# A change to a kernel

A Trainium2 kernel in Tile. Each change is traced through the code before it is run; then its result is given, and at the end why.

## The inputs

From the reference program:

~~~python
D_MODEL = 2048
BATCH = 1
SEQ = 128
DEPTH = 1
DEC_BATCH = 1
DEC_SEQ = 512
PAST_LEN = 128
GRID_W = 64
MIX_W = D_MODEL
GROUP_W = MIX_W // 4
POOL_WINDOWS = (2, 4, 8, 16)
POOL_CH = GROUP_W // len(POOL_WINDOWS)
LRU_W = GROUP_W
LRU_BLOCKS = 8
LRU_BLOCK_W = LRU_W // LRU_BLOCKS
LRU_CONV = 4
LRU_C = 8.0
CM_W = GROUP_W
CM_CONV = 31
NA_HEADS = 8
NA_HEAD_DIM = GROUP_W // NA_HEADS
NA_KH = 8
NA_KW = 16
Q_BLOCK = 128
D_FF = ((8 * D_MODEL // 3 + 255) // 256) * 256
N_MOD = 6
P_POOL = 0
P_LRU_X = P_POOL + GROUP_W
P_LRU_G = P_LRU_X + LRU_W
P_CM = P_LRU_G + LRU_W
P_QKV = P_CM + 2 * CM_W
D_IN = P_QKV + 3 * GROUP_W
EPS = 1e-6
NEG_INF = -1e30
kernel_name = 'hybrid_pool_lru_conv_natten_prefix_step'
~~~

The reference program's inputs, by name, type and shape:

~~~text
x_prompt: float32 [1, 128, 2048]
x_sample: float32 [1, 512, 2048]
cache_k: float32 [1, 1, 128, 8, 64]
cache_v: float32 [1, 1, 128, 8, 64]
state_lru: float32 [1, 1, 2, 512]
c: float32 [1, 2048]
c_ctx: float32 [2048]
w_ada: float32 [1, 2048, 12288]
b_ada: float32 [1, 12288]
g_pre_mix: float32 [1, 2048]
g_post_mix: float32 [1, 2048]
g_pre_ffn: float32 [1, 2048]
g_post_ffn: float32 [1, 2048]
w_in: float32 [1, 2048, 4096]
pool_w: float32 [1, 4, 128, 128]
pool_scale: float32 [1, 512]
lru_conv_w: float32 [1, 4, 512]
lru_conv_b: float32 [1, 512]
lru_gate_w: float32 [1, 2, 2, 8, 64, 64]
lru_gate_b: float32 [1, 2, 2, 512]
lru_lambda: float32 [1, 2, 512]
cm_dw_w: float32 [1, 31, 512]
cm_dw_b: float32 [1, 512]
cm_ln_g: float32 [1, 512]
cm_ln_b: float32 [1, 512]
cm_pw_w: float32 [1, 512, 512]
cm_pw_b: float32 [1, 512]
na_rpb: float32 [1, 8, 15, 31]
w_out: float32 [1, 2048, 2048]
ffn_w1: float32 [1, 2048, 5632]
ffn_w3: float32 [1, 2048, 5632]
ffn_w2: float32 [1, 5632, 2048]
~~~

## The kernel

This version passes the check below. Parts that the changes do not touch are left out, as marked.

~~~python
from contextlib import ExitStack
import concourse.bass as bass
import concourse.tile as tile
from concourse import mybir
from concourse._compat import with_exitstack
F32 = mybir.dt.float32
F32R = mybir.dt.float32r
AF = mybir.ActivationFunctionType
ALU = mybir.AluOpType
AX = mybir.AxisListType
P = 128
D = 2048
TP = 128
TS = 512
T = TP + TS
NT = T // P
KD = D // P
KH = 4
NFF = 44
TH = T // 2
KP = KD // 2
CHUNKS = (8, 8, 8, 8, 8, 4)
NC = len(CHUNKS)
XA = 384
EPS = 1e-6
GW = 64
WINDOWS = (2, 4, 8, 16)
SEQS = ((0, TP), (TP, TS))
V_GPM, V_GPF, V_PS, V_LCW, V_LCB, V_LGB, V_LAM, V_H0 = 0, 16, 32, 36, 52, 56, 72, 80
V_DWW, V_DWB, V_LNG, V_LNB, V_PWB, V_BADA = 88, 212, 216, 220, 224, 228
NV = 228 + 96
def f32(ap):
    return ap.bitcast(F32)
class Stream:
    def __init__(self, nc, pools, part_pools):
        self.nc, self.pools, self.part_pools = nc, pools, part_pools
        self.items, self.pieces = [], []
        self.loaded = self.cut = self.at = 0
        self.ahead = 0
        self.out = {k: 0 for k in pools}
        self.part_out = [0] * len(part_pools)
        self.raw, self.parts = {}, {}
    def add(self, src, dims, split, where="raw"):
        j = len(self.items)
        self.items.append((src, dims, split, where))
        self.pieces += [(j, 0), (j, 1)] if split else [(j, None)]
    @staticmethod
    def size(dims):
        n = 1
        for x in dims:
            n *= x
        return n
    def view(self, t, dims):
        v = t[:, 0:self.size(dims)]
        if len(dims) == 2:
            v = v.rearrange("p (a b) -> p a b", a=dims[0])
        if len(dims) == 3:
            v = v.rearrange("p (a b c) -> p a b c", a=dims[0], b=dims[1])
        return v
    def load(self):
        while self.loaded < len(self.items):
            src, dims, split, where = self.items[self.loaded]
            pool, most = self.pools[where]
            if self.out[where] >= most:
                return
            t = pool().tile([P, 1024], F32, tag="raw", name=f"raw{self.loaded}")
            self.nc.sync.dma_start(out=self.view(t, dims), in_=src)
            self.raw[self.loaded] = t
            self.out[where] += 1
            self.loaded += 1
    def cut_ahead(self, upto):
        while self.cut <= upto and self.cut < len(self.pieces):
            j, half = self.pieces[self.cut]
            if j >= self.loaded:
                return
            src, dims, split, where = self.items[j]
            if split:
                free = [i for i, (pool, most) in enumerate(self.part_pools) if self.part_out[i] < most]
                if not free:
                    return
                i = free[0]
                pool = self.part_pools[i][0]()
                n = self.size(dims) // 2
                t = self.raw[j][:, half * n:half * n + n]
                hi = pool.tile([P, 512], F32R, tag="hi", name=f"hi{self.cut}")
                lo = pool.tile([P, 512], F32R, tag="lo", name=f"lo{self.cut}")
                self.nc.scalar.copy(hi[:, 0:n], t)
                self.nc.vector.tensor_tensor(out=lo[:, 0:n], in0=t, in1=f32(hi[:, 0:n]), op=ALU.subtract)
                self.parts[self.cut] = (hi, lo, i)
                self.part_out[i] += 1
                if half:
                    self.raw.pop(j)
                    self.out[where] -= 1
            self.cut += 1
# ... lines 95 to 107 left out
        j, half = self.pieces[i]
        src, dims, split, where = self.items[j]
# ... lines 110 to 115 left out
def backbone(ctx: ExitStack, tc: tile.TileContext, a, outs):
    nc = tc.nc
    y_all, o_k, o_v, o_st = outs
    pool = lambda name, bufs=1, **kw: ctx.enter_context(tc.tile_pool(name=name, bufs=bufs, **kw))
# ... lines 120 to 122 left out
    rawp = wctx.enter_context(tc.tile_pool(name="rawp", bufs=4))
    partp = wctx.enter_context(tc.tile_pool(name="partp", bufs=4))
    rowp = wctx.enter_context(tc.tile_pool(name="rowp", bufs=2))
    wsctx, ractx = ExitStack(), ExitStack()
    wslots = wsctx.enter_context(tc.tile_pool(name="wslots", bufs=8, side="right"))
    rap = ractx.enter_context(tc.tile_pool(name="rap", bufs=1, side="right"))
    ps = pool("ps", 8, space=bass.MemoryType.PSUM)
    dram = pool("dram", 1, space=bass.MemoryType.DRAM)
    def bank(name):
        return ps.tile([P, 512], F32, tag="b", name=name)
    def mm(out, lhsT, rhs, start, stop):
        nc.tensor.matmul(out=out, lhsT=lhsT, rhs=rhs, start=start, stop=stop)
    vec = const.tile([P, NV], F32, name="vec")
    cst = const.tile([P, P + 96], F32, name="cst")
    ident = cst[:, 0:P]
    ones = const.tile([P, 1], F32, name="ones")
    eps = const.tile([P, 1], F32, name="eps")
    cs = const.tile([P, KD, 32], F32, name="cs")
    S1 = const.tile([P, KD, 2], F32, name="S1")
    H1 = const.tile([P, KD, 2], F32, name="H1")
    S2 = const.tile([P, KD, 2], F32, name="S2")
    H2 = const.tile([P, KD, 2], F32, name="H2")
    gm1 = const.tile([P, 512], F32, name="gm1")
    gm2 = const.tile([P, 512], F32, name="gm2")
    lc = const.tile([P, 2, 8], F32, name="lc")
    sm = const.tile([P, 8, 8], F32, name="sm")
    ssq = const.tile([P, NT, 8], F32, name="ssq")
    mask = cst[:, P:P + 96].rearrange("p (t j) -> p t j", t=3)
    HALF = (slice(0, XA), slice(XA, T))
    RG = [[(rap.tile([P, 4, XA], F32R, name=f"RA{w}{k}") if h == 0 else
            wslots.tile([P, 4, T - XA], F32R, tag="w", name=f"RB{w}{k}")) for k in range(KD // 4)]
# ... lines 154 to 157 left out
    def split_r(k, t):
        for h, s in enumerate(HALF):
            nc.scalar.copy(Rh[k][h], t[:, s])
    def low_r(k, t):
        for h, s in enumerate(HALF):
            nc.vector.tensor_tensor(out=Rl[k][h], in0=t[:, s], in1=f32(Rh[k][h]), op=ALU.subtract)
    pools = {"row": rowp}
    def scope(name, bufs=1, **kw):
        c = ExitStack()
        return c.enter_context(tc.tile_pool(name=name, bufs=bufs, **kw)), c
    def small(name):
        return smallp.tile([P, 1], F32, tag="r", name=name, bufs=12)
    def rsqrt_steps(r, v, t):
        nc.scalar.activation(out=r, in_=v, func=AF.Sqrt)
        nc.vector.reciprocal(out=r, in_=r)
        yield
        nc.vector.tensor_tensor(out=t, in0=v, in1=r, op=ALU.mult)
        nc.vector.tensor_tensor(out=t, in0=t, in1=r, op=ALU.mult)
        yield
        nc.vector.tensor_scalar(out=t, in0=t, scalar1=-0.5, scalar2=1.5, op0=ALU.mult, op1=ALU.add)
        nc.vector.tensor_tensor(out=r, in0=r, in1=t, op=ALU.mult)
    def rsqrt(r, v, t):
        for _ in rsqrt_steps(r, v, t):
            pass
    def token_sum(b, src, first, last):
        for t in range(NT):
            mm(b[:, t:t + 1], src[:, t * P:(t + 1) * P], ones, first, last)
    def spread(v, name):
        bs = [bank(name + "a"), bank(name + "b")]
        for t in range(NT):
            b, c = (bs[0], t) if t < 3 else (bs[1], t - 3)
            mm(b[:, c * P:(c + 1) * P], v[:, t:t + 1].to_broadcast([P, P]), ident, True, True)
        return bs
    ud = dram.tile([32, P, T], F32, name="ud")
    x2d = dram.tile([NT, P, D], F32, name="x2d")
    gd = dram.tile([2, 2, D], F32, name="gd")
    ed = dram.tile([2, P, 2, TH], F32, name="ed")
    ggd = dram.tile([NFF // 2, P, 2, T], F32, name="ggd")
    more = {"n": 0}
    class Count:
        def __init__(self, key):
            self.key = key
        def __gt__(self, n):
            return more[self.key] > n
    st = Stream(nc, {"raw": (lambda: rawp, 4), "ada": (lambda: pools["ada"], 5)},
                [(lambda: partp, 4), (lambda: pools["part"], Count("n"))])
    w_in, w_out, w1, w3, w2 = a["w_in"], a["w_out"], a["w1"], a["w3"], a["w2"]
    def ada_item(m0, sub, k):
        return (a["w_mod"][m0 // 3, sub, k], (2, 512), False, "ada" if m0 == 0 else "raw")
    def gate_item(m, half, k):
        return (a["w_gate"][m // 3, half, k], (4, 256), False)
    order = []
    for i in range(4):
# ... lines 211 to 219 left out
    N_KEPT = 8
    first_order = [order[n][2] for n in range(31, -1, -1)]
    def step(items, emit):
        for it in items:
            st.add(*it)
        return emit
    def add(pairs):
        return [step(items, emit) for items, emit in pairs]
    def merge(main, side, upto=None):
        upto = upto or len(main)
        out, j = [], 0
        for i, m in enumerate(main):
            out.append(m)
            e = min(len(side), (len(side) * (i + 1) + upto - 1) // upto)
            out += side[j:e]
            j = e
        return out + side[j:]
    fillers = []
    def advance(n=1):
        for _ in range(n):
            for f in list(fillers):
                try:
                    next(f)
                except StopIteration:
                    fillers.remove(f)
    def drain():
        while fillers:
            advance()
    acc_bank = {}
    def ada_steps(m0, sub, dS, dH, vg, then=None):
        def one(k):
            def emit():
                g = st.take()
                if k == 0:
                    acc_bank[m0, sub] = bank(f"ada{m0}_{sub}")
                b = acc_bank[m0, sub]
                for j in range(4):
                    mm(b[32 * j:32 * j + 32, 0:256], cs[:, k, :],
                       g[:, j // 2, 256 * (j % 2):256 * (j % 2) + 256], k == 0, k == KD - 1)
                if k == KD - 1:
                    fillers.append(ada_end(m0, sub, dS, dH, vg, then))
            return [ada_item(m0, sub, k)], emit
        return [one(k) for k in range(KD)]
    def ada_end(m0, sub, dS, dH, vg, then):
        b = acc_bank.pop((m0, sub))
        t = pools["row"].tile([P, 512], F32, tag="row", name=f"am{m0}_{sub}")
# ... lines 266 to 287 left out
    def gate_steps(m, dst, row):
        def one(k, half):
            cc = slice(half * 256, half * 256 + 256)
            def emit():
                if k == 0:
                    acc_bank[m] = bank(f"gate{m}_{half}")
                if k == KD - 4:
                    rws = [pools["row"].tile([P, 512], F32, tag="row", name=f"row{m}_{half}_{i}", bufs=2) for i in range(2)]
                    for i in range(2):
                        nc.gpsimd.dma_start(out=rws[i][:, cc], in_=a["rows"][row, i, :, cc])
                    acc_bank[m, "rows"] = rws
                b = acc_bank[m]
                g = st.take()
                for q in range(4):
                    mm(b[32 * q:32 * q + 32, 0:256], cs[:, k, :], g[:, q, :], k == 0, k == KD - 1)
                if k == KD - 1:
                    b = acc_bank.pop(m)
                    rws = acc_bank.pop((m, "rows"))
                    nc.vector.tensor_tensor(out=dst[:, cc], in0=b[:, 0:256], in1=rws[0][:, cc], op=ALU.add)
                    nc.vector.tensor_tensor(out=dst[:, cc], in0=dst[:, cc], in1=rws[1][:, cc], op=ALU.mult)
                    if half:
                        for cond in range(2):
                            nc.gpsimd.dma_start(out=gd[row, cond].rearrange("(q x) -> q x", q=4),
                                                in_=dst[cond:P:32, :])
            return [gate_item(m, half, k)], emit
        return [one(k, half) for half in range(2) for k in range(KD)]
# ... lines 314 to 316 left out
    def gemm_b(b0, b1, hi, lo, ks, first, last):
        for kk, k in enumerate(ks):
            s0, s1 = first and kk == 0, last and kk == len(ks) - 1
            for w, r, x, y in ((hi, Rh, s0, False), (hi, Rl, False, False), (lo, Rh, False, s1)):
                if b0 is not None:
                    mm(b0[:, 0:XA], w[:, kk, :], r[k][0], x, y)
                if b1 is not None:
                    mm(b1[:, 0:T - XA], w[:, kk, :], r[k][1], x, y)
    def sb(name):
        return pools["s"].tile([P, T], F32, tag="s", name=name)
    def part_load(n):
        if n >= N_KEPT and n < 32:
            f = order[n][2]
            t = sb(f"u{f}")
            nc.sync.dma_start(out=t, in_=ud[f])
            parts[f] = t
# ... lines 333 to 348 left out
        def both():
            emit(0)
            emit(1)
# ... lines 352 to 388 left out
    def put_y(k, b0, b1, func, bias, scale):
        tmp = sb(f"y{k}")
        for h, (b, s) in enumerate(((b0, HALF[0]), (b1, HALF[1]))):
            n = s.stop - s.start
            kw = {} if bias is None else {"bias": bias}
            nc.scalar.activation(out=Rh[k][h], in_=b[:, 0:n], func=func, scale=scale, **kw)
            nc.scalar.activation(out=tmp[:, s], in_=b[:, 0:n], func=func, scale=scale, **kw)
        low_r(k, tmp)
    def put_f32(k, t):
        split_r(k, t)
        low_r(k, t)
    Y_CM, Y_POOL, Y_ATT, Y_LRU = 0, 4, 8, 12
    row_of = {Y_POOL: 0, Y_LRU: 4, Y_CM: 8, Y_ATT: 12}
    y_att, y_lru = {}, {}
    def attention():
        raws, combs, vtoks, kvps = {}, {}, {}, {}
        def load_raw(hp):
            r_ = sb(f"rpb{hp}")[:, 0:512].rearrange("p (e x) -> p e x", e=2)
            nc.gpsimd.dma_start(out=r_, in_=a["rpb"][:, 2 * hp:2 * hp + 2, :])
            raws[hp] = r_
        def pre(hp):
            r_ = raws.pop(hp)
            comb = pools["x"].tile([P, 3, 512], F32, tag="comb", name=f"comb{hp}")
# ... lines 412 to 430 left out
            vtok = pools["x"].tile([P, 8, P], F32, tag="vtok", name=f"vtok{hp}", bufs=2)
            kvp = pools["x"].tile([P, 2, P], F32, tag="kvp", name=f"kvp{hp}", bufs=2)
# ... lines 433 to 448 left out
        def cols(t):
            return (0, 24) if t == 0 else (16 * t - 8, 24 if t == 3 else 32)
        def score(hp, t):
# ... lines 452 to 464 left out
            prs = [pools["x"].tile([P, 384], F32, tag="pr", name=f"pr{hp}_{t}_{e}", bufs=2) for e in range(2)]
            s4s = [pools["x"].tile([P, 4], F32, tag="s4", name=f"s4{hp}_{t}_{e}", bufs=6) for e in range(2)]
# ... lines 467 to 498 left out
        def turn(hp, t, prs):
            res = []
            for e in range(2):
                pr = prs[e]
                pb = bank(f"pt{hp}_{t}_{e}")
                pt = pools["x"].tile([P, 384], F32, tag="ptt", name=f"ptt{hp}_{t}_{e}", bufs=2)
# ... lines 505 to 567 left out
    def conv():
        for i in range(4):
# ... lines 570 to 576 left out
            side = pools["x"].tile([P, T], F32, tag="side", name=f"side{i}", bufs=2)
# ... lines 578 to 581 left out
            for n, d in enumerate([d for d in range(-15, 16) if d]):
                for s0, m in SEQS:
# ... lines 584 to 588 left out
                    else:
                        t = pools["x"].tile([P, TS], F32, tag="tap", name=f"tap{i}_{n}_{s0}", bufs=4)
# ... lines 591 to 601 left out
    def conformer_end():
        pw = pools["x"].tile([P, 4, 512], F32, tag="pw", name="pw")
# ... lines 604 to 640 left out
        for _ in range(2):
# ... lines 642 to 673 left out
        def mix_(g):
            o = outs_.pop(g)
            bs = [bank(f"pl{g}a"), bank(f"pl{g}b")]
            for h, s in enumerate(HALF):
                mm(bs[h][:, 0:s.stop - s.start], pwt[:, g, :], o[:, s], True, True)
            put_y(Y_POOL + g, bs[0], bs[1], AF.Copy, None, vec[:, V_PS + g:V_PS + g + 1])
# ... lines 680 to 689 left out
    def lru():
        x_ = pools["x"]
        xb, hf, gws, ri, ms_ = {}, {}, {}, {}, {}
        def load_gw(d):
            for g in range(2):
                gw = sb(f"gw{d}{g}")[:, 0:512].rearrange("p (i c) -> p i c", i=4)
                nc.gpsimd.dma_start(out=gw, in_=a["gate_w"][:, 8 * d + 4 * g:8 * d + 4 * g + 4, :])
                gws[d, g] = gw
        def gates(d, i):
            for g in range(2):
                idx = (d * 2 + g) * 4 + i
                bs = [bank(f"lg{idx}a"), bank(f"lg{idx}b")]
                for h, s in enumerate(HALF):
                    mm(bs[h][:, 0:s.stop - s.start], gws[d, g][:, i, :], xb[i][:, s], True, True)
                o = x_.tile([P, T], F32, tag="l", name=f"lr{idx}", bufs=8)
                for h, s in enumerate(HALF):
                    nc.scalar.activation(out=o[:, s], in_=bs[h][:, 0:s.stop - s.start], func=AF.Sigmoid,
                                         bias=vec[:, V_LGB + idx:V_LGB + idx + 1])
                ri[i, g] = o
        def decays(d, i):
            c = d * 4 + i
            m_ = sb(f"lm{c}")
            nc.scalar.activation(out=m_, in_=ri[i, 0], func=AF.Tanh, scale=lc[:, 1, c:c + 1])
            nc.scalar.activation(out=ri[i, 0], in_=ri[i, 0], func=AF.Exp, scale=lc[:, 0, c:c + 1])
            nc.gpsimd.tensor_tensor(out=ri[i, 1], in0=ri[i, 1], in1=xb[i], op=ALU.mult)
            if d == 1:
                xb.pop(i)
            ms_[i] = m_
# ... lines 718 to 785 left out
    def mixers():
        pools["x"], c = scope("mixp")
        yield from conv()
        yield from conformer_end()
        c.close()
        pools["x"], c = scope("lrup")
        yield from lru()
        c.close()
        pools["x"], c = scope("attp")
        yield from attention()
        c.close()
# ... lines 797 to 814 left out
    def h_low(k):
        low_r(k, xt[k])
        xt[k] = None
    def h_make(k):
        t = xt[k]
        for cond, s in ((0, slice(0, TP)), (1, slice(TP, T))):
            nc.vector.tensor_scalar(out=t[:, s], in0=t[:, s], scalar1=S1[:, k, cond:cond + 1],
                                    scalar2=H1[:, k, cond:cond + 1], op0=ALU.mult, op1=ALU.add)
        split_r(k, t)
        if k % 4:
            h_low(k - 1)
        if k % 4 == 3:
            h_low(k)
    def norms():
        for k in range(4, KD):
            nc.vector.tensor_tensor(out=xt[k], in0=xt[k], in1=rs1, op=ALU.mult)
            if k % 2:
                yield
# ... lines 833 to 846 left out
    def wout_step(n, gi, ts):
        y0, kg = kgroups[gi]
        def emit():
# ... lines 850 to 852 left out
            if gi == 5 and 0 in ts:
                gbank["G"] = pools["y"].tile([P, 512], F32, tag="g0", name=f"g0_{n}")
                gate_rows(0, 0, gbank["G"], slice(n * 512, n * 512 + 512))
            for kk in range(2):
# ... lines 857 to 859 left out
                for t in ts:
# ... lines 861 to 863 left out
                    if s1:
                        b = wbank.pop(t)
                        cc = slice(n * 512, n * 512 + 512)
                        if t not in mix:
                            mix[t] = pools["y" if t < 2 else "x"].tile([P, D], F32, tag="mix", name=f"mix{t}",
                                                                       bufs=2 if t < 2 else 3)
                        jk = pools["x"].tile([P, 512], F32, tag="tm", name=f"jk{n}_{t}", bufs=3)
                        nc.scalar.activation(out=jk, in_=b, func=AF.Square, accum_out=ssq[:, t, n:n + 1])
                        g = gbank.pop("G") if t == 0 else gbank[1][:, cc]
                        nc.vector.tensor_tensor(out=mix[t][:, cc], in0=b, in1=g, op=ALU.mult)
                advance()
        return [(w_out[kg, n], (2, 512), True)], emit
    p_wo = [add([wout_step(0, gi, range(NT)) for gi in range(8)])]
    p_wo.append(add(merge([wout_step(1, gi, range(NT)) for gi in range(8)], later[:16])))
    p_wo.append(add(merge([wout_step(n, gi, (0, 1, 2)) for n in (2, 3) for gi in range(8)], later[16:])))
    p_wo.append(add([wout_step(n, gi, (3, 4)) for n in (2, 3) for gi in range(8)]))
    NP = 7
    ch, cl = [None] * NP, [None] * NP
    A = {}
    units = [(p, wh) for p in range(NFF // 2) for wh in range(2)]
    raw, half, held, cs_, bk = {}, {}, {}, {}, {}
    room = [[lambda: wslots, 0], [lambda: pools["w"], 0]]
    def slot(name, dt=F32):
        for i, r in enumerate(room):
            if r[1] > 0:
                r[1] -= 1
                return r[0]().tile([P, KP, P], dt, tag="w", name=name), i
        raise AssertionError("no slot for " + name)
    def give(got):
        room[got[1]][1] += 1
    def left():
        return sum(r[1] for r in room)
    EARLY = 4
    steps = [(u_, i) for i in range(2) for u_ in range(EARLY)]
    steps += [(u_, i) for u_ in range(len(units)) for i in range(2 if u_ < EARLY else 0, NP)]
    B11, B21, B12, B22 = (0, 0), (1, 0), (0, 1), (1, 1)
    loads = [(u_, kf, True) for kf in (B11, B21) for u_ in range(EARLY)]
    loads += [(u_, kf, False) for u_ in range(len(units)) for kf in (B11, B21, B12, B22)]
    at = {"load": 0}
    def load_weights(spare, until=None):
        while at["load"] < len(loads) and left() > spare and until not in raw:
            u_, kf, early = loads[at["load"]]
            p, wh = units[u_]
            got = slot(f"B{kf[0] + 1}{kf[1] + 1}_{wh}_{p}_{int(early)}")
            nc.sync.dma_start(out=got[0], in_=(w1 if wh == 0 else w3)[p, kf[0], kf[1]])
            raw[u_, kf, early] = got
            at["load"] += 1
    def block(u_, kf, early=False):
        if (u_, kf, early) not in raw:
            load_weights(0, (u_, kf, early))
        return raw[u_, kf, early]
    def minus(out, x, y):
        nc.vector.tensor_tensor(out=out[0], in0=x[0], in1=y[0], op=ALU.subtract)
    def weight_sum(s):
        u_, i = steps[s]
        early = u_ < EARLY and i < 2
        keep = False
        if i == 0:
            t, keep = block(u_, B11, early), not early
        elif i == 1:
            t, keep = block(u_, B21, early), not early
        elif i == 2:
            b22 = block(u_, B22)
# ... lines 927 to 945 left out
        half[s] = (t, keep, hi)
    def weight_low(s):
        t, keep, hi = half.pop(s)
        u_, i = steps[s]
        lo = slot(f"lo{i}_{u_}", F32R)
        nc.vector.tensor_tensor(out=lo[0], in0=t[0], in1=f32(hi[0]), op=ALU.subtract)
        if not keep:
            give(t)
        held[s] = (hi, lo)
    def product(s):
        u_, i = steps[s]
        hi, lo = held.pop(s)
        b = bk[s] = bank(f"m{i}_{u_}")
        o = b[:, 0:TH]
        for j in range(KP):
            mm(o, hi[0][:, j, :], ch[i][:, j, :], j == 0, False)
            mm(o, hi[0][:, j, :], cl[i][:, j, :], False, False)
        for j in range(KP):
            mm(o, lo[0][:, j, :], ch[i][:, j, :], False, j == KP - 1)
        give(lo)
        give(hi)
    def gather(s):
        u_, i = steps[s]
        p, wh = units[u_]
        c = cs_[wh]
        if 2 <= u_ < EARLY and i < 2:
            c11, c12 = c[:, 0, TH:T], c[:, 1, TH:T]
        else:
            c11, c12 = c[:, 0, 0:TH], c[:, 1, 0:TH]
        c21, c22 = c[:, 0, TH:T], c[:, 1, TH:T]
        second = c[:, :, TH:T]
        b = bk.pop(s)[:, 0:TH]
        both = b.rearrange("p (o t) -> p o t", o=1).to_broadcast([P, 2, TH])
        def plus(o, x):
            nc.vector.tensor_tensor(out=o, in0=x, in1=o, op=ALU.add)
        if i == 0:
            nc.scalar.copy(c11, b)
            nc.scalar.copy(c12, b)
        elif i == 1:
            plus(c11, b)
            if 2 <= u_ < EARLY:
                nc.gpsimd.dma_start(out=ed[wh], in_=second)
        elif i == 2:
            if 2 <= u_ < EARLY:
                nc.gpsimd.dma_start(out=c[:, :, 0:TH], in_=ed[wh])
            nc.vector.scalar_tensor_tensor(out=c21, in0=b, scalar=-1.0, in1=c12, op0=ALU.mult, op1=ALU.add)
        elif i == 3:
            plus(c12, b)
            nc.scalar.copy(c22, c12)
        elif i == 4:
            plus(second, both)
        elif i == 5:
            plus(c[:, 1, :].rearrange("p (o t) -> p o t", o=2), both)
            plus(c21, b)
        else:
            plus(c12, b)
            if wh == 0:
                nc.scalar.activation(out=c, in_=c, func=AF.Silu)
            else:
                nc.vector.tensor_tensor(out=c, in0=c, in1=cs_[0], op=ALU.mult)
                nc.gpsimd.dma_start(out=ggd[p], in_=c)
    def token_slot(name, dt=F32R, where=None):
        return pools[where or "c"].tile([P, KP, TH], dt, tag="c", name=name)
    QS = [slice(2 * q, 2 * q + 2) for q in range(4)]
    def token_parts(i, src, before=None):
        for q in range(5):
            if q < 4:
                if before is not None:
                    before(q)
                nc.scalar.copy(ch[i][:, QS[q], :], src(q))
            if q:
                nc.vector.tensor_tensor(out=cl[i][:, QS[q - 1], :], in0=src(q - 1), in1=f32(ch[i])[:, QS[q - 1], :],
                                        op=ALU.subtract)
            if q % 2:
                yield
    def token_op(out, x, y, op):
        return lambda q: nc.vector.tensor_tensor(out=out[:, QS[q], :], in0=x[:, QS[q], :], in1=y[:, QS[q], :], op=op)
    def token_sums(i):
        a11, a12, a21, a22 = (A.get(k) for k in ((0, 0), (0, 1), (1, 0), (1, 1)))
        if i == 6:
            s4 = [slot(f"s4_{q}") for q in range(4)]
            v = [g[0].rearrange("p a b -> p (a b)")[:, 0:2 * TH].rearrange("p (a b) -> p a b", a=2) for g in s4]
            for q in range(4):
                nc.vector.tensor_tensor(out=v[q], in0=a12[:, QS[q], :], in1=a22[:, QS[q], :], op=ALU.subtract)
            ch[i], cl[i] = token_slot("ch6", where="c1"), token_slot("cl6", where="c2")
            for _ in token_parts(i, lambda q: v[q]):
                pass
            for g in s4:
                give(g)
            return
        src, before = {2: (a22, None), 3: (a22, token_op(a22, a21, a22, ALU.add)),
                       4: (a21, token_op(a21, a11, a21, ALU.subtract)),
                       5: (a22, token_op(a22, a22, a11, ALU.subtract))}[i]
        w = ("c2", "c1") if i == 5 else ("c3", "c3")
        if i == 5:
            for q in range(4):
                before(q)
            before = None
        ch[i], cl[i] = token_slot(f"ch{i}", where=w[0]), token_slot(f"cl{i}", where=w[1])
        for _ in token_parts(i, lambda q: src[:, QS[q], :], before):
            pass
    gh, gl, acc, late, gated = {}, {}, {}, [], {}
    F0 = [sum(CHUNKS[:c]) for c in range(NC)]
    def g_load(p):
        if p < NFF // 2:
            r = pools["x"].tile([P, 2, T], F32, tag="graw", name=f"graw{p}", bufs=2)
            nc.gpsimd.dma_start(out=r, in_=ggd[p])
            gh["raw", p] = r
    def g_split(p):
        r = gh.pop(("raw", p))
        for e in range(2):
            f = 2 * p + e
            gh[f] = pools["g"].tile([P, T], F32R, tag="gh", name=f"gh{f}")
            gl[f] = pools["g"].tile([P, T], F32R, tag="gl", name=f"gl{f}")
            nc.scalar.copy(gh[f], r[:, e, :])
            nc.vector.tensor_tensor(out=gl[f], in0=r[:, e, :], in1=f32(gh[f]), op=ALU.subtract)
    def ff2_step(c, n, kg):
        cc = slice(n * 512, n * 512 + 512)
        cf = CHUNKS[c]
        last = c == NC - 1
        by_tile = last and n >= 2
        def evac(t, n):
            b = wbank.pop(t)
            cc = slice(n * 512, n * 512 + 512)
            if c == 0:
                if t not in acc:
                    acc[t] = pools["x"].tile([P, D], F32, tag="acc", name=f"acc{t}", bufs=5)
                nc.scalar.copy(acc[t][:, cc], b)
            else:
                nc.vector.tensor_tensor(out=acc[t][:, cc], in0=b, in1=acc[t][:, cc], op=ALU.add)
            if last:
                jk = pools["x"].tile([P, 512], F32, tag="jk", name=f"jf{n}_{t}")
                nc.scalar.activation(out=jk, in_=acc[t][:, cc], func=AF.Square, accum_out=ssq[:, t, n:n + 1])
                g = G2[:, 0 if t == 0 else 1, cc]
                if n < 2:
                    (nc.gpsimd if n else nc.vector).tensor_tensor(out=acc[t][:, cc], in0=acc[t][:, cc], in1=g, op=ALU.mult)
                else:
                    gated[t, n] = tailp.tile([P, 512], F32, tag="gt", name=f"gt{n}_{t}", bufs=4)
                    (nc.gpsimd if n == 2 else nc.vector).tensor_tensor(out=gated[t, n], in0=acc[t][:, cc], in1=g, op=ALU.mult)
                if n == 3:
                    final(t)
        def part(t, kk, hi, lo):
            tt = slice(t * P, (t + 1) * P)
            f = F0[c] + kk
            mm(wbank[t], gh[f][:, tt], hi[:, 0, :], kk == 0, False)
            mm(wbank[t], gh[f][:, tt], lo[:, 0, :], False, False)
            mm(wbank[t], gl[f][:, tt], hi[:, 0, :], False, kk == cf - 1)
        def emit():
            for h in range(2):
                kk = 2 * kg + h
                if by_tile:
                    late.append(st2.take(hold=len(late)))
                    continue
                hi, lo = st2.take()
                for t in range(NT):
                    if kk == 0:
                        wbank[t] = bank(f"f2_{c}_{n}_{t}")
                    part(t, kk, hi, lo)
                    if kk == cf - 1:
                        evac(t, n)
                advance(1)
            if len(late) == 8:
                for t in range(NT):
                    for i in range(8):
                        if i % 4 == 0:
                            wbank[t] = bank(f"f2l_{i}_{t}")
                        part(t, i % 4, *late[i])
                        if i % 4 == 3:
                            evac(t, 2 + i // 4)
        return [(w2[F0[c] // 2 + kg, n], (2, 512), True)], emit
    def final(t):
        e, v, rs, w = small(f"ef{t}"), small(f"vf{t}"), small(f"rf{t}"), small(f"wf{t}")
        nc.vector.tensor_reduce(out=e, in_=ssq[:, t, 0:3], axis=AX.X, op=ALU.add)
        nc.vector.tensor_scalar(out=e, in0=e, scalar1=1.0 / D, scalar2=EPS, op0=ALU.mult, op1=ALU.add)
        nc.vector.tensor_scalar(out=v, in0=ssq[:, t, 3:4], scalar1=1.0 / D, scalar2=e,
                                op0=ALU.mult, op1=ALU.add)
        rsqrt(rs, v, w)
        for n in (2, 3, 0, 1):
            cc = slice(n * 512, n * 512 + 512)
            o = acc[t][:, cc]
            if n == 0 or (n == 1 and t < NT - 1):
                nc.scalar.activation(out=o, in_=o, func=AF.Copy, scale=rs)
                nc.gpsimd.tensor_tensor(out=o, in0=o, in1=x2s[t][:, cc], op=ALU.add)
            else:
                nc.vector.scalar_tensor_tensor(out=o, in0=gated.pop((t, n)) if n >= 2 else o, scalar=rs,
                                               in1=x2s[t][:, cc], op0=ALU.mult, op1=ALU.add)
            if n % 2:
                cw = slice((n - 1) * 512, (n + 1) * 512)
                nc.sync.dma_start(out=y_all[t * P:(t + 1) * P, cw], in_=acc[t][:, cw])
    def rms_scale(t, n, name, at=0):
        v, r, w = small("v" + name), small("r" + name), small("w" + name)
        nc.vector.tensor_reduce(out=v, in_=ssq[:, t, at:at + n], axis=AX.X, op=ALU.add)
        nc.vector.tensor_scalar(out=v, in0=v, scalar1=1.0 / D, scalar2=EPS, op0=ALU.mult, op1=ALU.add)
        rsqrt(r, v, w)
        return r
    def gate_rows(row, cond, to, cols=slice(0, D)):
        nc.gpsimd.dma_start(out=to, in_=gd[row, cond:cond + 1, cols].to_broadcast([P, cols.stop - cols.start]))
    def run(lst):
        for e in lst:
            e()
    def decay():
        lam = vec[:, V_LAM:V_LAM + 8]
        z, s_, q_, p_, m_ = (sm[:, i, :] for i in range(5))
# ... lines 1149 to 1194 left out
    st.ahead = 12
# ... lines 1196 to 1220 left out
    G = pools["y"].tile([P, D], F32, tag="G", name="G")
# ... lines 1222 to 1226 left out
    def x_load(t, n):
        if t < NT:
            x = pools["x"].tile([P, 512], F32, tag="xt", name=f"xm{t}_{n}", bufs=4)
            nc.gpsimd.dma_start(out=x, in_=a["x"][t * P:(t + 1) * P, n * 512:(n + 1) * 512])
            x_next[t, n] = x
    def chain_a(t):
        xp = pools["x"]
        rs = rms_scale(t, 4, f"m{t}")
        for n in range(4):
            cc = slice(n * 512, n * 512 + 512)
            nc.vector.scalar_tensor_tensor(out=mix[t][:, cc], in0=mix[t][:, cc], scalar=rs, in1=x_next.pop((t, n)),
                                           op0=ALU.mult, op1=ALU.add)
            x_load(t + 1, n)
            if n == 1:
                yield
        nc.gpsimd.dma_start(out=x2d[t], in_=mix[t])
        for n in range(4):
            cc = slice(n * 512, n * 512 + 512)
            jk = xp.tile([P, 512], F32, tag="tm", name=f"jm{n}_{t}", bufs=3)
            nc.scalar.activation(out=jk, in_=mix[t][:, cc], func=AF.Square, accum_out=ssq[:, t, 4 + n:5 + n])
        yield
        r2 = rms_scale(t, 4, f"n{t}", 4)
        dg = xp.tile([P, P], F32, tag="dg", name=f"dg{t}", bufs=4)
        nc.vector.tensor_scalar(out=dg, in0=ident, scalar1=r2, scalar2=None, op0=ALU.mult)
        dgs[t] = dg
        yield
    def chain_b(t, h=None):
        cond = 0 if t == 0 else 1
        dg = dgs[t]
        halves = [x for x in range(2) if t * P < (x + 1) * TH and (t + 1) * P > x * TH]
        h = halves[0] if h is None else h
        lo_, hi_ = max(t * P, h * TH), min((t + 1) * P, (h + 1) * TH)
        n = hi_ - lo_
        for kq in range(4):
            b = bank(f"tp{t}_{h}_{kq}")
            for j in range(4):
                k = 4 * kq + j
                mm(b[:, j * P:j * P + n], mix[t][:, k * P:(k + 1) * P], dg[:, lo_ - t * P:hi_ - t * P], True, True)
            for j in range(4):
                k = 4 * kq + j
                o = A[h, k % 2][:, k // 2, lo_ - h * TH:hi_ - h * TH]
                if j % 2:
                    nc.vector.tensor_scalar(out=o, in0=b[:, j * P:j * P + n], scalar1=S2[:, k, cond:cond + 1],
                                            scalar2=H2[:, k, cond:cond + 1], op0=ALU.mult, op1=ALU.add)
                else:
                    nc.scalar.activation(out=o, in_=b[:, j * P:j * P + n], func=AF.Identity,
                                         scale=S2[:, k, cond:cond + 1], bias=H2[:, k, cond:cond + 1])
            yield
    def idle(n):
        for _ in range(n):
            yield
    def one_by_one(*gens):
        for g in gens:
            yield from g
# ... lines 1281 to 1286 left out
    A[0, 0], A[0, 1] = (token_slot(f"a1{k + 1}", F32, "c1") for k in range(2))
    ch[0], cl[0] = token_slot("ch0", where="c1"), token_slot("cl0", where="c1")
    fillers.append(one_by_one(chain_a(0), chain_a(1), chain_b(0), chain_a(2), chain_b(1), idle(1), chain_b(2, 0),
                              token_parts(0, lambda q: A[0, 0][:, QS[q], :])))
    for idx, e in enumerate(p_wo[3]):
        e()
        if idx in (9, 11, 13, 15):
            room[0][1] += 2
        if idx == 9:
            load_weights(0)
        if idx == 12:
            weight_sum(0)
            weight_low(0)
        if idx == 14:
            weight_sum(1)
            weight_low(1)
            load_weights(0)
    drain()
    part_ctx.close()
    y_ctx.close()
    pools["c2"], c2_ctx = scope("c2", 5, side="right")
    A[1, 0], A[1, 1] = (token_slot(f"a2{k + 1}", F32, "c2") for k in range(2))
    ch[1], cl[1] = token_slot("ch1", where="c2"), token_slot("cl1", where="c2")
    ct_ = pools["c2"].tile([P, 2, 2, T], F32, tag="c", name="cs")
    cs_[0], cs_[1] = ct_[:, 0], ct_[:, 1]
    fillers.append(one_by_one(chain_a(3), chain_a(4), token_parts(1, lambda q: A[0, 1][:, QS[q], :]),
                              chain_b(2, 1), chain_b(3), chain_b(4)))
    n = len(steps)
    def up(s_):
        if s_ + 2 < n:
            u_, i = steps[s_ + 2]
            if ch[i] is None:
                token_sums(i)
            weight_sum(s_ + 2)
        if s_:
            gather(s_ - 1)
        if s_ + 2 < n:
            weight_low(s_ + 2)
        product(s_)
    for s_ in range(n):
        if s_ == 6:
            drain()
            x_ctx.close()
            wctx.close()
            pools["c3"], c3_ctx = scope("c3", 6)
            pools["w"], w_ctx = scope("wp", 3)
            room[1][1] = 3
            load_weights(4)
        up(s_)
        load_weights(2 if s_ < 6 else 4 if s_ < NP * EARLY else 3)
        if s_ < 6:
            advance(4)
    gather(n - 1)
    w_ctx.close()
    c3_ctx.close()
    c2_ctx.close()
    c1_ctx.close()
    wsctx.close()
    raw2, raw2_ctx = scope("raw2", 4)
    part2, part2_ctx = scope("part2", 4)
    pools["x"], f_ctx = scope("fp")
    pools["g"], g_ctx = scope("gp", 16, side="right")
    st2 = Stream(nc, {"raw": (lambda: raw2, 4)}, [(lambda: part2, 4), (lambda: pools["part"], Count("n"))])
    st = st2
    pools["row"] = pools["x"]
    g2 = gate_steps(5, gm2, 1)
    ff = []
    for c in range(NC):
        lst = [ff2_step(c, n, kg) for n in range(4) for kg in range(CHUNKS[c] // 2)]
        ff.append(add(merge(lst, g2[16 * (c - 1):16 * c]) if c in (1, 2) else lst))
    st2.ahead = 4
    st2.load()
    more["n"] = 0
    g_load(0)
    g_load(1)
    for p in range(CHUNKS[0] // 2):
        g_split(p)
        g_load(p + 2)
    for c in range(NC - 1):
        todo = list(range(F0[c + 1] // 2, (F0[c + 1] + CHUNKS[c + 1]) // 2)) if c + 1 < NC - 1 else []
        for i, e in enumerate(ff[c]):
            e()
            if todo and i % 3 == 2:
                p = todo.pop(0)
                g_split(p)
                g_load(p + 2)
        for f in range(F0[c], F0[c] + CHUNKS[c]):
            gh.pop(f), gl.pop(f)
    g_ctx.close()
    pools["g"], g_ctx = scope("gq", 4)
    for p in range(F0[NC - 1] // 2, NFF // 2):
        g_split(p)
        g_load(p + 2)
    tailp, t_ctx = scope("tailp", side="right")
    G2 = tailp.tile([P, 2, D], F32, name="G2")
    for cond in range(2):
        gate_rows(1, cond, G2[:, cond, :])
    x2s = []
    for t in range(NT):
        x = tailp.tile([P, D], F32, name=f"x2_{t}")
        nc.gpsimd.dma_start(out=x, in_=x2d[t])
        x2s.append(x)
    pools["part"], part_ctx = scope("partx2", 4, side="right")
    more["n"] = 4
    run(ff[NC - 1])
    more["n"] = 0
    part_ctx.close()
    t_ctx.close()
    g_ctx.close()
    f_ctx.close()
    part2_ctx.close()
    raw2_ctx.close()
    ms.__exit__(None, None, None)
_IN_ORDER = (
    [3, 2, 1, 0] + [x + i for i in range(3, -1, -1) for x in (28, 24, 20)]
    + [x + i for i in range(3, -1, -1) for x in (8, 4)] + [x + i for i in range(3, -1, -1) for x in (16, 12)]
)
_CONST = {}
def _constants():
    import numpy as np
    if not _CONST:
        m = np.full((8, 16, 3, 32), -1e30, np.float32)
        for ty, t in enumerate((0, 1, 3)):
            for cl in range(16):
                s = min(max(16 * t + cl - 8, 0), 48) - (16 * t - 8)
                m[:, cl, ty, s:s + 16] = 0.0
        _CONST["cst"] = np.concatenate([np.eye(128, dtype=np.float32), m.reshape(128, 96)], axis=1)
# ... lines 1414 to 1421 left out
def _layout(x):
    import numpy as np
    A = {k: np.asarray(v) for k, v in x.items()}
# ... lines 1425 to 1469 left out
def kernel(**inputs):
# ... lines 1471 to 1475 left out
    for name, v in _layout(inputs).items():
        v = _np.ascontiguousarray(v)
        arrays[f"in_{name}_dram"] = v
        args[name] = nc.dram_tensor(f"in_{name}_dram", v.shape, mybir.dt.from_np(v.dtype), kind="ExternalInput").ap()
    outs = []
    for i, shape in enumerate(((T, D), (TP, 512), (TP, 512), (2, 512))):
        outs.append(nc.dram_tensor(f"out_{i}_dram", shape, F32, kind="ExternalOutput").ap())
# ... lines 1483 to 1489 left out
~~~

## The check

Each version is built for the chip and then run in the instruction-level simulator with its race detector on. The run must end, and the outputs must be finite and agree with the reference within bounds. A version can fail by a data race, a semaphore race, a deadlock, NaN or inf, wrong values, a read of memory that it has not written, or a refusal by the build. The simulator fills memory that was never written with NaN and refuses most reads of bytes that still belong to an earlier tile. Tile gives a tile its slot at its first write; tiles of one tag take their slots in the order in which the code first writes them, while other ready work may be reordered; a deadlock over slots is found when the kernel is built.

## Change 1, to the kernel above

~~~diff
--- before.py
+++ after.py
@@ -60,10 +60,10 @@
     def load(self):
         while self.loaded < len(self.items):
             src, dims, split, where = self.items[self.loaded]
-            pool, most = self.pools[where]
+            pool, most, *tag = self.pools[where]
             if self.out[where] >= most:
                 return
-            t = pool().tile([P, 1024], F32, tag="raw", name=f"raw{self.loaded}")
+            t = pool().tile([P, 1024], F32, tag=(tag or ["raw"])[0], name=f"raw{self.loaded}")
             self.nc.sync.dma_start(out=self.view(t, dims), in_=src)
             self.raw[self.loaded] = t
             self.out[where] += 1
@@ -191,7 +191,7 @@
     ud = dram.tile([32, P, T], F32, name="ud")
     x2d = dram.tile([NT, P, D], F32, name="x2d")
     gd = dram.tile([2, 2, D], F32, name="gd")
-    ed = dram.tile([2, P, 2, TH], F32, name="ed")
+    ed = dram.tile([12, P, 2, TH], F32, name="ed")
     ggd = dram.tile([NFF // 2, P, 2, T], F32, name="ggd")
     more = {"n": 0}
     class Count:
@@ -881,7 +881,7 @@
     ch, cl = [None] * NP, [None] * NP
     A = {}
     units = [(p, wh) for p in range(NFF // 2) for wh in range(2)]
-    raw, half, held, cs_, bk = {}, {}, {}, {}, {}
+    raw, half, held, cs_, bk, far_ = {}, {}, {}, {}, {}, {}
     room = [[lambda: wslots, 0], [lambda: pools["w"], 0]]
     def slot(name, dt=F32):
         for i, r in enumerate(room):
@@ -893,11 +893,11 @@
         room[got[1]][1] += 1
     def left():
         return sum(r[1] for r in room)
-    EARLY = 4
-    steps = [(u_, i) for i in range(2) for u_ in range(EARLY)]
+    EARLY = 10
+    steps = [(0, 0), (1, 0), (0, 1), (1, 1)] + [(u_, i) for u_ in range(2, EARLY) for i in range(2)]
     steps += [(u_, i) for u_ in range(len(units)) for i in range(2 if u_ < EARLY else 0, NP)]
     B11, B21, B12, B22 = (0, 0), (1, 0), (0, 1), (1, 1)
-    loads = [(u_, kf, True) for kf in (B11, B21) for u_ in range(EARLY)]
+    loads = [(u_, (B11, B21)[i], True) for u_, i in steps[:2 * EARLY]]
     loads += [(u_, kf, False) for u_ in range(len(units)) for kf in (B11, B21, B12, B22)]
     at = {"load": 0}
     def load_weights(spare, until=None):
@@ -968,10 +968,13 @@
         u_, i = steps[s]
         p, wh = units[u_]
         c = cs_[wh]
-        if 2 <= u_ < EARLY and i < 2:
-            c11, c12 = c[:, 0, TH:T], c[:, 1, TH:T]
-        else:
-            c11, c12 = c[:, 0, 0:TH], c[:, 1, 0:TH]
+        c11, c12 = c[:, 0, 0:TH], c[:, 1, 0:TH]
+        far = 2 <= u_ < EARLY
+        if far and i < 2:
+            if i == 0:
+                far_[u_] = slot(f"far{u_}")
+            fv = far_[u_][0].rearrange("p a b -> p (a b)")[:, 0:2 * TH].rearrange("p (a b) -> p a b", a=2)
+            c11, c12 = fv[:, 0, :], fv[:, 1, :]
         c21, c22 = c[:, 0, TH:T], c[:, 1, TH:T]
         second = c[:, :, TH:T]
         b = bk.pop(s)[:, 0:TH]
@@ -983,11 +986,12 @@
             nc.scalar.copy(c12, b)
         elif i == 1:
             plus(c11, b)
-            if 2 <= u_ < EARLY:
-                nc.gpsimd.dma_start(out=ed[wh], in_=second)
+            if far:
+                nc.gpsimd.dma_start(out=ed[u_], in_=fv)
+                give(far_.pop(u_))
         elif i == 2:
-            if 2 <= u_ < EARLY:
-                nc.gpsimd.dma_start(out=c[:, :, 0:TH], in_=ed[wh])
+            if far:
+                nc.gpsimd.dma_start(out=c[:, :, 0:TH], in_=ed[u_])
             nc.vector.scalar_tensor_tensor(out=c21, in0=b, scalar=-1.0, in1=c12, op0=ALU.mult, op1=ALU.add)
         elif i == 3:
             plus(c12, b)
@@ -1046,17 +1050,22 @@
             pass
     gh, gl, acc, late, gated = {}, {}, {}, [], {}
     F0 = [sum(CHUNKS[:c]) for c in range(NC)]
-    def g_load(p):
+    def g_load(p, where=None):
         if p < NFF // 2:
-            r = pools["x"].tile([P, 2, T], F32, tag="graw", name=f"graw{p}", bufs=2)
-            nc.gpsimd.dma_start(out=r, in_=ggd[p])
+            if where:
+                r = pools[where].tile([P, 2, T], F32, tag="c", name=f"graw{p}")
+            else:
+                r = pools["x"].tile([P, 2, T], F32, tag="graw", name=f"graw{p}", bufs=2)
+            nc.sync.dma_start(out=r, in_=ggd[p])
             gh["raw", p] = r
     def g_split(p):
         r = gh.pop(("raw", p))
+        chunk = max(c for c in range(NC) if F0[c] <= 2 * p)
+        gp = pools["g" if chunk == NC - 1 else f"g{chunk % 2}"]
         for e in range(2):
             f = 2 * p + e
-            gh[f] = pools["g"].tile([P, T], F32R, tag="gh", name=f"gh{f}")
-            gl[f] = pools["g"].tile([P, T], F32R, tag="gl", name=f"gl{f}")
+            gh[f] = gp.tile([P, T], F32R, tag="gh", name=f"gh{f}")
+            gl[f] = gp.tile([P, T], F32R, tag="gl", name=f"gl{f}")
             nc.scalar.copy(gh[f], r[:, e, :])
             nc.vector.tensor_tensor(out=gl[f], in0=r[:, e, :], in1=f32(gh[f]), op=ALU.subtract)
     def ff2_step(c, n, kg):
@@ -1080,7 +1089,7 @@
                 if n < 2:
                     (nc.gpsimd if n else nc.vector).tensor_tensor(out=acc[t][:, cc], in0=acc[t][:, cc], in1=g, op=ALU.mult)
                 else:
-                    gated[t, n] = tailp.tile([P, 512], F32, tag="gt", name=f"gt{n}_{t}", bufs=4)
+                    gated[t, n] = wslots.tile([P, 512], F32, tag="w", name=f"gt{n}_{t}")
                     (nc.gpsimd if n == 2 else nc.vector).tensor_tensor(out=gated[t, n], in0=acc[t][:, cc], in1=g, op=ALU.mult)
                 if n == 3:
                     final(t)
@@ -1323,8 +1332,10 @@
         if s_ + 2 < n:
             weight_low(s_ + 2)
         product(s_)
-    for s_ in range(n):
-        if s_ == 6:
+    sums_at = {8: 2, 11: 3, 13: 4, 15: 5, 17: 6}
+    st2 = Stream(nc, {"raw": (lambda: wslots, 4, "w")}, [(lambda: pools["part2"], 4), (lambda: pools["part"], Count("n"))])
+    for s_ in range(n - 1):
+        if s_ == 7:
             drain()
             x_ctx.close()
             wctx.close()
@@ -1332,39 +1343,50 @@
             pools["w"], w_ctx = scope("wp", 3)
             room[1][1] = 3
             load_weights(4)
+        if s_ in sums_at:
+            token_sums(sums_at[s_])
         up(s_)
-        load_weights(2 if s_ < 6 else 4 if s_ < NP * EARLY else 3)
-        if s_ < 6:
-            advance(4)
-    gather(n - 1)
+        load_weights(3 if s_ < 7 else 4 if s_ < 2 * EARLY + 5 else 3)
+        if s_ < 7:
+            advance(3)
+        if s_ == n - 6:
+            g_load(0, "c1")
+            g_load(1, "c1")
+    pools["row"] = None
+    g2 = gate_steps(5, gm2, 1)
+    ff = []
+    st = st2
+    for c in range(NC):
+        lst = [ff2_step(c, n_, kg) for n_ in range(4) for kg in range(CHUNKS[c] // 2)]
+        ff.append(add(merge(lst, g2[16 * (c - 1):16 * c]) if c in (1, 2) else lst))
+    st2.ahead = 4
+    room[0][1] -= 4
+    assert room[0][1] >= 0
+    st2.load()
+    gather(n - 2)
+    product(n - 1)
     w_ctx.close()
     c3_ctx.close()
+    pools["part2"], part2_ctx = scope("part2", 4)
+    more["n"] = 0
+    pools["g0"], ga_ctx = scope("ga", 8)
+    st2.cut_ahead(3)
+    g_split(0)
+    g_split(1)
+    gather(n - 1)
     c2_ctx.close()
     c1_ctx.close()
-    wsctx.close()
-    raw2, raw2_ctx = scope("raw2", 4)
-    part2, part2_ctx = scope("part2", 4)
-    pools["x"], f_ctx = scope("fp")
-    pools["g"], g_ctx = scope("gp", 16, side="right")
-    st2 = Stream(nc, {"raw": (lambda: raw2, 4)}, [(lambda: part2, 4), (lambda: pools["part"], Count("n"))])
-    st = st2
+    pools["x"], f_ctx = scope("fp", side="right")
     pools["row"] = pools["x"]
-    g2 = gate_steps(5, gm2, 1)
-    ff = []
-    for c in range(NC):
-        lst = [ff2_step(c, n, kg) for n in range(4) for kg in range(CHUNKS[c] // 2)]
-        ff.append(add(merge(lst, g2[16 * (c - 1):16 * c]) if c in (1, 2) else lst))
-    st2.ahead = 4
-    st2.load()
-    more["n"] = 0
-    g_load(0)
-    g_load(1)
-    for p in range(CHUNKS[0] // 2):
-        g_split(p)
-        g_load(p + 2)
+    pools["g1"], gb_ctx = scope("gb", 8, side="right")
+    g_load(2)
+    g_load(3)
     for c in range(NC - 1):
         todo = list(range(F0[c + 1] // 2, (F0[c + 1] + CHUNKS[c + 1]) // 2)) if c + 1 < NC - 1 else []
         for i, e in enumerate(ff[c]):
+            if c == 0 and i < 2:
+                g_split(i + 2)
+                g_load(i + 4)
             e()
             if todo and i % 3 == 2:
                 p = todo.pop(0)
@@ -1372,7 +1394,8 @@
                 g_load(p + 2)
         for f in range(F0[c], F0[c] + CHUNKS[c]):
             gh.pop(f), gl.pop(f)
-    g_ctx.close()
+    gb_ctx.close()
+    ga_ctx.close()
     pools["g"], g_ctx = scope("gq", 4)
     for p in range(F0[NC - 1] // 2, NFF // 2):
         g_split(p)
@@ -1392,10 +1415,10 @@
     more["n"] = 0
     part_ctx.close()
     t_ctx.close()
+    f_ctx.close()
     g_ctx.close()
-    f_ctx.close()
     part2_ctx.close()
-    raw2_ctx.close()
+    wsctx.close()
     ms.__exit__(None, None, None)
 _IN_ORDER = (
     [3, 2, 1, 0] + [x + i for i in range(3, -1, -1) for x in (28, 24, 20)]
~~~

### Trace

1. The diff, in order.
 - `Stream.load` takes an optional tag.
 - `ed` grows to 12 entries.
 - `far_` is added and `EARLY` becomes 10. `steps` starts (0,0),(1,0),(0,1),(1,1),(2,0),(2,1)..., and `loads` follows it.
 - `gather` parks units 2 to 9 in a "w" slot, then in `ed[u_]`.
 - `g_load` goes to the sync queue and can use pool "c1". `g_split` picks g0, g1 or g.
 - `gated` moves to `wslots`, tag "w".
 - The main loop drains at 7, uses `sums_at`, and calls `advance(3)` for `s_ < 7`. Its last product and gather follow it.
 - Stream 2 is created earlier over `wslots`. Pools ga, gb, part2 and fp are rearranged, with new close orders.

2. Slots. Does the far slot exhaust `room`? Eight slots are granted at idx 9, 11, 13 and 15.
 - At entry to s_=0, steps 0 and 1 hold 4, raw holds steps 2 and 3, and 2 are left.
 - s_=0: hi leaves 1, lo leaves 0, `give(t)` makes 1, and product makes 3.
 - s_=1: 3, 2, 1, 2, 4; one load leaves 3. The trips s_=2 to 4 repeat this.
 - s_=5: hi 2, far (2,0) 1, lo 0, give 1, product 3; nothing is loaded.
 - s_=6: `block` loads step 8 (2 left), hi 1, far returned 2, lo 1, give 2, product 4, load leaves 3.
 - s_=7: three more slots make 6, and `load_weights(4)` leaves 4; hi 3, far 2, lo 1, give 2, product 4.
 - s_=8: hi 3, far back 4, lo 3, give 4, product 6, loads down to 4.
 - At s_=17 four are left, which is exactly what `token_sums(6)` takes.
 No assertion fires in the printed early part. The inner lines of `weight_sum` for i >= 2 are left out.

3. `far_` contents. `fv` views 640 of the 1024 floats in a slot as [P,2,320]. At i=0 both halves are written, at i=1 `plus(c11, b)` updates the first, and then `ed[u_]` is stored. Index 9 fits 12. At i=2 the same [P,2,TH] shape comes back from `ed[u_]` into `c[:, :, 0:TH]`. The values match the old scheme, and both the store and the reload are accesses to the tracked tile `ed`.

4. Order of first writes for the moved steps. The old list ran (0,0),(1,0),(2,0),(3,0) before any i=1 step, so `product(4)` was the first to read `ch[1]` and `cl[1]`. Now `steps[2]` is (0,1), so `product(2)` executes `mm(o, hi[0][:, j, :], ch[i][:, j, :], ...)` with i=1. Who has written `ch[1]` by then?
 Its only writer is `token_parts(1, ...)`, inside the filler `one_by_one(chain_a(3), chain_a(4), token_parts(1, ...), chain_b(2, 1), ...)`. `drain()` ran just before that filler was appended, so it is the only filler and has not started.

5. Yields are counted by hand. `chain_a` yields at n == 1, after the Square loop, and after `dgs[t] = dg`, which is three. `rms_scale` uses `rsqrt`, which consumes its generator and adds none.
 - next 1 to 3 end at the three yields of chain_a(3).
 - next 4 to 6 end at the three yields of chain_a(4).
 - next 7 enters `token_parts`: ch q0, q1 and cl q0.
 - next 8: ch q2, q3 and cl q1, q2.
 - next 9: cl q3.

6. Calls are counted against that. Trip s_=0 does `up(0)` and then `advance(3)`, total 3. Trip s_=1 does `up(1)` and then `advance(3)`, total 6. Trip s_=2 does `up(2)` before its own advance: `weight_sum(4)`, `gather(1)`, `weight_low(4)`, `product(2)`. Neither `gather`, `weight_low` nor `product` advances a filler. So `product(2)` is traced with six nexts done and `token_parts(1)` not entered. The old code had 4 x 4 = 16 nexts before `product(4)`, enough for all nine.

7. Could the scheduler put the writes first? Dependencies are taken from the traced order: the matmul precedes the writes, so the later copy is ordered behind the read as a write-after-read. Nothing creates a read-after-write edge. `ch[1]` and `cl[1]` are new tiles in "c2", allocated after `drain()`, and no earlier line writes them. The first 24 matmuls of `product(2)` read all of `ch[1]` and `cl[1]` with nothing in them. The `ch[i] is None` guard in `up` does not help: `ch[1]` is already a tile object, and `token_sums` has no entry for i=1.
 By s_=3 nine nexts have been made, so `product(3)` is in order. The fault belongs to trip 2 alone, and it occurs on every schedule.

8. `token_sums` order: 2, 3, 4, 5, 6 at s_=8, 11, 13, 15, 17, all after the drain at 7 completes A. The in-place updates keep their old order. Step 20, the first with i=2, has its weights built in `up(18)`. This closes.

9. `g_load(0, "c1")` at s_ = n-6 follows `product(n-7)`, the last reader of `ch[0]` and `cl[0]`; 1280 floats fit the 2560-float slot. `g_split` in chunk 0: p0 and p1 before the loop, p2 at i=0, p3 at i=1. They are needed at i=0, 1, 2 and 3. Alternating g0 and g1 leaves 8 slots per tag for a chunk's 8 values of f.

10. Space in the last chunk, in bytes: wslots 32768, part2 16384, gq 20480, G2 16384, x2 40960, partx2 16384, fp (acc 40960, graw 10240, jk 2048, row 4096) 57344, sum 200704. The printed constants are about 9400 and the small tiles 384, for about 210500. The Trainium skill's SBUF page gives about 208 KiB usable, 212992. It fits by roughly 2.5 KB, if the left-out pool lines add nothing. Pool nesting: wslots, fp, gb and tail on the right; part2 and ga on the left. The side of c1 is in left-out lines, but x_ctx closing before c1 suggests the right.

11. Stream 2 takes 4 "w" slots after `room[0][1] -= 4`. Only hi and lo of step n-1 should still be held, so the assertion should hold. `gated` tiles come after the last raw loads, and at most a few are alive.

12. Weighing: the slot and space suspicions close on the printed lines. The read in step 6 does not, and it is certain. `product(2)` should consume `ch[1]` and `cl[1]` before any instruction writes them. The expected failure is a read of unwritten memory or of bytes still owned by an earlier tile. NaN in the sums, or a stop at the build because the tile has no slot yet, are less likely faces of the same fault.

Verdict before the run: it reads memory that it has not written, or goes out of bounds (chance of passing: 7 in 100).

### Result

The version read memory that it had not written, or went out of bounds.

~~~text
RuntimeError: Attempt to read data for sbuf tensor ch1_9520 (id: 1395) accessed memory that's potentially conflicting with
  - ptt3_2_1_7226 (line 504, id: 1009)
  - ptt3_3_0_7284 (line 504, id: 1016)
  - ptt3_3_1_7291 (line 504, id: 1017)
  - ptt3_4_1_7358 (line 504, 
~~~

## Trying a fix

Step 6 already found this: the message's `ch1_9520` is `ch[1]`, read by `product(2)`. The `ptt3_…` tiles, made at line 504, are earlier owners of its bytes; the message is cut after them. Nine nexts are needed before trip 2, and two trips of `advance(3)` give six.

~~~diff
--- before.py
+++ after.py
@@ -1349,5 +1349,5 @@
         load_weights(3 if s_ < 7 else 4 if s_ < 2 * EARLY + 5 else 3)
         if s_ < 7:
-            advance(3)
+            advance(5 if s_ < 2 else 3)
         if s_ == n - 6:
             g_load(0, "c1")
~~~

Trips 0 and 1 now make ten nexts, so `ch[1]` and `cl[1]` are fully written before `product(2)`. The tenth only runs more of `chain_b(2, 1)`, whose banks are emptied at once, and no "w" slot count moves. The step order and `EARLY = 10` stay. The remaining risk is a fault hidden until now: slots in the left-out lines of `weight_sum`, the pool nesting, or the roughly 2.5 KB margin in the last chunk. Chance of passing: 82 in 100.

The patched version passed the check.

The run confirms that ten nexts before `product(2)` remove the fault and that the slots, pool nesting and space hold in the check; the patched version was not run on a chip. The patch cures the order. It gives up part of the even spread of filler work, with four more nexts in trips 0 and 1 together. Placing `token_parts(1, ...)` ahead of `chain_a(3)` in `one_by_one` is another possible place to mend; that was not run.

## Why change 1 failed

The deciding rule, that memory must be written before it is read, comes from the terms of the check. In the kernel before the change, i=1 first came at `product(4)`, behind 16 nexts, so the writes were traced first. A chip would be harmed too (not run): the array would multiply leftover bytes, giving wrong sums for unit 0 and so wrong values in `ggd[0]` and in what is computed from it.

The trace in hindsight. The forecast was right, by the true cause. Steps 4 to 6 decided it, and they hold: the place of the first read, the nexts that write, and the nexts made by then all recount. The slot trips of step 2 and the 200704 bytes of step 10 recount as well.

Step 10 on the side of `c1` and the left-out pool lines, step 11 with "should hold" and "at most a few", and step 2 on the inner lines of `weight_sum` rested on guesses or left-out code. The patched version differs from the failing one only in the `advance` line and passed, so slots, space, pool nesting and the assertion are settled for the simulator and the build.

To carry over. When a change reorders steps that consume tiles filled by a step-wise generator, count the yields before the write and the advances before the new first read; a change in `advance` and a moved first use must be checked together.
